# Interleaving the layer-0 modulation products with the mixer's gate projections

A Trainium2 kernel in Tile, reviewed for correctness before it was run.

## The reference

~~~python
import math
import jax, jax.numpy as jnp
from jax import lax
import numpy as np
D_MODEL = 1024
BATCH = 1
SEQ = 256
DEPTH = 2
GRID_W = 64
HEAD_DIM = 128
ATTN_WIDTH = D_MODEL
N_HEADS = ATTN_WIDTH // HEAD_DIM
N_KV_HEADS = 2
GROUP = N_HEADS // N_KV_HEADS
KV_WIDTH = N_KV_HEADS * HEAD_DIM
Q_BLOCK = 128
ROPE_THETA = 10000.0
ROPE_HALF = HEAD_DIM // 2
POOL_WINDOWS = (2, 4, 8, 16)
N_POOL_GROUPS = 4
POOL_WIDTH = D_MODEL // 2
POOL_GROUP_DIM = POOL_WIDTH // N_POOL_GROUPS
IN_COLS = ATTN_WIDTH + 2 * KV_WIDTH + POOL_WIDTH + 2 * D_MODEL
N_PEER_HEADS = 8
PEER_QUERY_DIM = 512
SUBKEY_DIM = PEER_QUERY_DIM // 2
N_KEYS = 128
N_EXPERTS = N_KEYS * N_KEYS
PEER_TOPK = 16
TOKEN_BLOCK = 128
N_ADA = 6
EPS = 1e-6
kernel_name = "hybrid_gqa_pool_peer_encoder"
def rms_norm(x, w):
    xf = x.astype(jnp.float32)
    y = xf * lax.rsqrt(jnp.mean(xf * xf, axis=-1, keepdims=True) + EPS)
    return (y * w.astype(jnp.float32)).astype(x.dtype)
def modulate(xn, shift, scale):
    return xn * (1.0 + scale[:, None, :]) + shift[:, None, :]
def axial_rope_angles(seq_len):
    rows = seq_len // GRID_W
    t = jnp.arange(rows * GRID_W)
    row = (t // GRID_W).astype(jnp.float32)
    col = (t % GRID_W).astype(jnp.float32)
    inv = 1.0 / (ROPE_THETA ** (jnp.arange(0, ROPE_HALF, 2, dtype=jnp.float32) / ROPE_HALF))
    return row[:, None] * inv, col[:, None] * inv
def rotate_half_dims(xh, ang):
    half = ROPE_HALF // 2
    cos = jnp.cos(ang)[None, :, None, :]
    sin = jnp.sin(ang)[None, :, None, :]
    xf = xh.astype(jnp.float32)
    x1, x2 = xf[..., :half], xf[..., half:]
    return jnp.concatenate([x1 * cos - x2 * sin, x2 * cos + x1 * sin], axis=-1).astype(xh.dtype)
def apply_axial_rope(x, ang_r, ang_c):
    return jnp.concatenate([rotate_half_dims(x[..., :ROPE_HALF], ang_r),
                            rotate_half_dims(x[..., ROPE_HALF:], ang_c)], axis=-1)
def blocked_bidirectional_gqa(q, k, v):
    B, S = q.shape[0], q.shape[1]
    nb = S // Q_BLOCK
    scale = 1.0 / math.sqrt(HEAD_DIM)
    qb = q.reshape(B, nb, Q_BLOCK, N_KV_HEADS, GROUP, HEAD_DIM).swapaxes(0, 1)
    def one_block(qblk):
        s = jnp.einsum('bqkgd,bskd->bkgqs', qblk, k).astype(jnp.float32) * scale
        p = jax.nn.softmax(s, axis=-1).astype(v.dtype)
        return jnp.einsum('bkgqs,bskd->bqkgd', p, v)
    ob = lax.map(one_block, qb)
    return ob.swapaxes(0, 1).reshape(B, S, N_HEADS * HEAD_DIM)
def multiscale_pool(u, pool_mix_w, pool_scale):
    B, S, _ = u.shape
    ug = u.reshape(B, S, N_POOL_GROUPS, POOL_GROUP_DIM).astype(jnp.float32)
    t = jnp.arange(S)
    outs = []
    for gi, w in enumerate(POOL_WINDOWS):
        xg = ug[:, :, gi, :]
        csum = jnp.concatenate([jnp.zeros((B, 1, POOL_GROUP_DIM), jnp.float32),
                                jnp.cumsum(xg, axis=1)], axis=1)
        lo = jnp.clip(t - w // 2, 0, S)
        hi = jnp.clip(t + w // 2, 0, S)
        cnt = (hi - lo).astype(jnp.float32)[None, :, None]
        outs.append((csum[:, hi] - csum[:, lo]) / cnt - xg)
    m = jnp.stack(outs, axis=2).astype(u.dtype)
    mixed = jnp.einsum('bsgc,gcd->bsgd', m, pool_mix_w).reshape(B, S, POOL_WIDTH)
    return mixed * pool_scale
def peer_ffn(xm, w_query, sub_keys, expert_u, expert_v):
    B, S, D = xm.shape
    nb = S // TOKEN_BLOCK
    xb = xm.reshape(B, nb, TOKEN_BLOCK, D).swapaxes(0, 1)
    def one_block(xblk):
        q = (xblk @ w_query).reshape(B, TOKEN_BLOCK, N_PEER_HEADS, 2, SUBKEY_DIM)
        s = jnp.einsum('bthpd,hpnd->bthpn', q, sub_keys).astype(jnp.float32)
        vals, idx = lax.top_k(s, PEER_TOPK)
        cand = (vals[..., 0, :, None] + vals[..., 1, None, :]).reshape(B, TOKEN_BLOCK, N_PEER_HEADS, PEER_TOPK * PEER_TOPK)
        cand_idx = (idx[..., 0, :, None] * N_KEYS + idx[..., 1, None, :]).reshape(B, TOKEN_BLOCK, N_PEER_HEADS, PEER_TOPK * PEER_TOPK)
        top_s, pos = lax.top_k(cand, PEER_TOPK)
        eidx = jnp.take_along_axis(cand_idx, pos, axis=-1)
        g = jax.nn.softmax(top_s, axis=-1).astype(xblk.dtype)
        u = expert_u[eidx]
        h = jnp.einsum('btd,bthkd->bthk', xblk, u)
        act = jax.nn.gelu(h, approximate=False) * g
        return jnp.einsum('bthk,bthkd->btd', act, expert_v[eidx])
    yb = lax.map(one_block, xb)
    return yb.swapaxes(0, 1).reshape(B, S, D)
def setup_inputs(seed: int = 0) -> dict:
    key = jax.random.key(seed)
    ks = jax.random.split(key, 20)
    f32 = jnp.float32
    nrm = lambda k, shape, s: (jax.random.normal(k, shape, f32) * s)
    return {
        "x": nrm(ks[0], (BATCH, SEQ, D_MODEL), 1.0),
        "c": nrm(ks[1], (BATCH, D_MODEL), 1.0),
        "ada_w": nrm(ks[2], (DEPTH, D_MODEL, N_ADA * D_MODEL), 0.5 * D_MODEL ** -0.5),
        "ada_b": nrm(ks[3], (DEPTH, N_ADA * D_MODEL), 0.01),
        "norm_mix_w": 1.0 + nrm(ks[4], (DEPTH, D_MODEL), 0.05),
        "w_in": nrm(ks[5], (DEPTH, D_MODEL, IN_COLS), D_MODEL ** -0.5),
        "q_norm_w": 1.0 + nrm(ks[6], (DEPTH, HEAD_DIM), 0.05),
        "k_norm_w": 1.0 + nrm(ks[7], (DEPTH, HEAD_DIM), 0.05),
        "w_attn_o": nrm(ks[8], (DEPTH, ATTN_WIDTH, D_MODEL), ATTN_WIDTH ** -0.5),
        "pool_mix_w": nrm(ks[9], (DEPTH, N_POOL_GROUPS, POOL_GROUP_DIM, POOL_GROUP_DIM), POOL_GROUP_DIM ** -0.5),
        "pool_scale": 1.0 + nrm(ks[10], (DEPTH, POOL_WIDTH), 0.05),
        "w_pool_o": nrm(ks[11], (DEPTH, POOL_WIDTH, D_MODEL), POOL_WIDTH ** -0.5),
        "w_out": nrm(ks[12], (DEPTH, D_MODEL, D_MODEL), D_MODEL ** -0.5),
        "norm_ffn_w": 1.0 + nrm(ks[13], (DEPTH, D_MODEL), 0.05),
        "w_query": nrm(ks[14], (DEPTH, D_MODEL, N_PEER_HEADS * PEER_QUERY_DIM), D_MODEL ** -0.5),
        "sub_keys": nrm(ks[15], (DEPTH, N_PEER_HEADS, 2, N_KEYS, SUBKEY_DIM), SUBKEY_DIM ** -0.5),
        "expert_u": nrm(ks[16], (DEPTH, N_EXPERTS, D_MODEL), D_MODEL ** -0.5),
        "expert_v": nrm(ks[17], (DEPTH, N_EXPERTS, D_MODEL), N_PEER_HEADS ** -0.5),
        "final_norm_w": 1.0 + nrm(ks[18], (D_MODEL,), 0.05),
    }
def reference(x, c, ada_w, ada_b, norm_mix_w, w_in, q_norm_w, k_norm_w, w_attn_o, pool_mix_w,
              pool_scale, w_pool_o, w_out, norm_ffn_w, w_query, sub_keys, expert_u, expert_v,
              final_norm_w):
    B, S, _ = x.shape
    ang_r, ang_c = axial_rope_angles(S)
    c_act = jax.nn.silu(c)
    splits = [ATTN_WIDTH, ATTN_WIDTH + KV_WIDTH, ATTN_WIDTH + 2 * KV_WIDTH,
              ATTN_WIDTH + 2 * KV_WIDTH + POOL_WIDTH, ATTN_WIDTH + 2 * KV_WIDTH + POOL_WIDTH + D_MODEL]
    for l in range(DEPTH):
        mod = c_act @ ada_w[l] + ada_b[l]
        sh1, sc1, g1, sh2, sc2, g2 = jnp.split(mod, N_ADA, axis=-1)
        xm = modulate(rms_norm(x, norm_mix_w[l]), sh1, sc1)
        proj = xm @ w_in[l]
        q, k, v, u_pool, ga, gp = jnp.split(proj, splits, axis=-1)
        q = rms_norm(q.reshape(B, S, N_HEADS, HEAD_DIM), q_norm_w[l])
        k = rms_norm(k.reshape(B, S, N_KV_HEADS, HEAD_DIM), k_norm_w[l])
        v = v.reshape(B, S, N_KV_HEADS, HEAD_DIM)
        q = apply_axial_rope(q, ang_r, ang_c).reshape(B, S, N_KV_HEADS, GROUP, HEAD_DIM)
        k = apply_axial_rope(k, ang_r, ang_c)
        attn = blocked_bidirectional_gqa(q, k, v) @ w_attn_o[l]
        pool = multiscale_pool(u_pool, pool_mix_w[l], pool_scale[l]) @ w_pool_o[l]
        merged = jax.nn.sigmoid(ga) * attn + jax.nn.sigmoid(gp) * pool
        x = x + g1[:, None, :] * (merged @ w_out[l])
        xf = modulate(rms_norm(x, norm_ffn_w[l]), sh2, sc2)
        x = x + g2[:, None, :] * peer_ffn(xf, w_query[l], sub_keys[l], expert_u[l], expert_v[l])
    return rms_norm(x, final_norm_w)
_drawn_inputs = setup_inputs
def setup_inputs(seed=0):
    import zlib
    import numpy as np
    out = dict(_drawn_inputs(seed))
    spreads = {}
    factors = {'ada_b': 4.011,
     'norm_mix_w': 3.816,
     'q_norm_w': 8.0,
     'k_norm_w': 8.0,
     'pool_scale': 4.168,
     'norm_ffn_w': 2.849}
    for name, (base, spread) in spreads.items():
        noise = np.random.default_rng([zlib.crc32(name.encode()), seed]).standard_normal(out[name].shape)
        drawn = base * np.exp(spread * noise) if base else spread * noise
        out[name] = __import__('jax').numpy.asarray(drawn.astype(out[name].dtype))
    for name, factor in factors.items():
        out[name] = (out[name] * factor).astype(out[name].dtype)
    return out
~~~

## The kernel before

This version read memory that it had not written, or went out of bounds:

~~~text
RuntimeError: Attempt to read data for sbuf tensor mods_99 (id: 14) accessed memory that's uninitialized
~~~

~~~python
from contextlib import ExitStack
import numpy as np
import concourse.bass as bass
import concourse.tile as tile
from concourse import mybir
from concourse._compat import with_exitstack
from concourse.masks import make_identity
F32 = mybir.dt.float32
F32R = mybir.dt.float32r
I32 = mybir.dt.int32
U32 = mybir.dt.uint32
AF = mybir.ActivationFunctionType
ALU = mybir.AluOpType
AX = mybir.AxisListType
P = 128
S = 256
D = 1024
NL = 2
NH = 8
NKV = 2
DH = 128
GRID_W = 64
WINDOWS = (2, 4, 8, 16)
PH = 8
NK = 128
K = 16
EPS = 1e-6
LOWEST = -3.4028234663852886e38
RUNS = [(a, K // (a + 1)) for a in range(K)]
NC = sum(n for _, n in RUNS)
TG = 4
NT = 2
@with_exitstack
def encoder_kernel(ctx, tc, x, c, ada_w, small, qkw, w_in1, w_in2, w_attn_o, mix_w, w_pool_o, w_out,
                   w_query, keys, expert_u, expert_v, band, rope, out, layers=NL):
    nc = tc.nc
    V, A, PE, G = nc.vector, nc.scalar, nc.tensor, nc.gpsimd
    const = ctx.enter_context(tc.tile_pool(name="const", bufs=1))
    half = ctx.enter_context(tc.tile_pool(name="half", bufs=2))
    raws = ctx.enter_context(tc.tile_pool(name="raws", bufs=4))
    wsp = ctx.enter_context(tc.tile_pool(name="wsp", bufs=2))
    xsp = ctx.enter_context(tc.tile_pool(name="xsp", bufs=1))
    hot = ctx.enter_context(tc.tile_pool(name="hot", bufs=2))
    tmp = ctx.enter_context(tc.tile_pool(name="tmp", bufs=1))
    psum = ctx.enter_context(tc.tile_pool(name="psum", bufs=2, space=bass.MemoryType.PSUM))
    def bank(tag):
        return psum.tile([P, 512], F32, name=tag, tag=tag, bufs=4 if tag == "y" else 2)
    def rawtile():
        return raws.tile([P, 1024], F32, name="raw", tag="raw")
    def split(src, shape):
        h = wsp.tile(shape, F32R, name="wh", tag="wh")
        lo = wsp.tile(shape, F32R, name="wl", tag="wl")
        A.activation(h, src, AF.Copy)
        V.tensor_tensor(lo, src, h.bitcast(F32), ALU.subtract)
        return h, lo
    def weights(src, shape):
        raw = rawtile()
        nc.sync.dma_start(raw, src)
        view = raw if len(shape) == 2 else raw.rearrange("p (a b) -> p a b", b=shape[2])
        if len(shape) == 4:
            view = raw.rearrange("p (a b c) -> p a b c", b=shape[2], c=shape[3])
        return split(view, shape)
    def mm3(acc, l, r, first, last):
        PE.matmul(acc, l[0], r[0], start=first, stop=False)
        PE.matmul(acc, l[0], r[1], start=False, stop=False)
        PE.matmul(acc, l[1], r[0], start=False, stop=last)
    def transposed_product(src, xs, chunks, acc):
        wt = weights(src, [P, 8, P])
        for dc in range(chunks):
            mm3(acc, (wt[0][:, dc], wt[1][:, dc]), (xs[0][:, dc], xs[1][:, dc]), dc == 0, dc == chunks - 1)
    xT = const.tile([P, 8, S], F32, name="xT")
    nc.sync.dma_start(xT, x)
    c_b = const.tile([P, D], F32, name="c_b")
    nc.sync.dma_start(c_b, bass.AP(tensor=c.tensor, offset=c.offset, ap=[[0, P], [1, D]]))
    smalls = const.tile([P, small.shape[1]], F32, name="smalls")
    G.dma_start(smalls, small)
    qkw_b = const.tile([P, NL, 2, DH], F32, name="qkw_b")
    G.dma_start(qkw_b, bass.AP(tensor=qkw.tensor, offset=qkw.offset, ap=[[0, P], [1, NL * 2 * DH]]))
    ident = const.tile([P, P], F32, name="ident")
    make_identity(nc, ident)
    mean_w = const.tile([P, P], F32, name="mean_w")
    V.memset(mean_w, 1.0 / D)
    iota = const.tile([P, P], F32, name="iota")
    G.iota(iota, pattern=[[1, P]], base=0, channel_multiplier=0, allow_small_or_imprecise_dtypes=True)
    ada_b = smalls[:, 0:96].rearrange("p (l m) -> p l m", l=NL)
    nmix = smalls[:, 96:112].rearrange("p (l m) -> p l m", l=NL)
    nffn = smalls[:, 112:128].rearrange("p (l m) -> p l m", l=NL)
    nfin = smalls[:, 128:136]
    pscale = smalls[:, 136:144].rearrange("p (l m) -> p l m", l=NL)
    sig = rawtile()
    A.activation(sig, c_b, AF.Sigmoid)
    V.tensor_tensor(c_b, c_b, sig, ALU.mult)
    mods = const.tile([P, NL, 48], F32, name="mods")
    scaled = const.tile([P, NL, 2, 8], F32, name="scaled")
    def ada(l, m):
        raw = rawtile()
        nc.sync.dma_start(raw, ada_w[l, m])
        V.scalar_tensor_tensor(raw, raw, 1.0, c_b, op0=ALU.mult, op1=ALU.mult,
                               accum_out=mods[:, l, m:m + 1])
    def ada_end(l, m):
        V.tensor_tensor(mods[:, l, m:m + 8], mods[:, l, m:m + 8], ada_b[:, l, m:m + 8], ALU.add)
    def ada_scale(l, which):
        w = (nmix, nffn)[which]
        V.scalar_tensor_tensor(scaled[:, l, which], mods[:, l, 24 * which + 8:24 * which + 16], 1.0, w[:, l],
                               op0=ALU.add, op1=ALU.mult)
    def rstd_of(r, v, t):
        V.tensor_scalar(v, v, EPS, None, op0=ALU.add)
        A.activation(r, v, AF.Sqrt)
        V.reciprocal(r, r)
        V.tensor_tensor(t, r, r, ALU.mult)
        V.tensor_tensor(t, t, v, ALU.mult)
        V.tensor_scalar(t, t, -0.5, 1.5, op0=ALU.mult, op1=ALU.add)
        V.tensor_tensor(r, r, t, ALU.mult)
    def rstd_cols(space):
        acc = bank("mm")
        for q in range(2):
            sq = space[:, 1024 * q:1024 * q + 1024].rearrange("p (a b) -> p a b", b=S)
            A.activation(sq, xT[:, 4 * q:4 * q + 4], AF.Square)
            for k in range(4):
                PE.matmul(acc[:, :S], mean_w, sq[:, k], start=(q == 0 and k == 0), stop=(q == 1 and k == 3))
        v, r, t = (space[:, 2048 + 256 * k:2304 + 256 * k] for k in range(3))
        V.tensor_copy(v, acc[:, :S])
        rstd_of(r, v, t)
        return r
    def xpair():
        return (xsp.tile([P, 8, S], F32R, name="xh", tag="xh"), xsp.tile([P, 8, S], F32R, name="xl", tag="xl"))
    def modulated(l, which, space):
        r = rstd_cols(space)
        xs = xpair()
        for dc in range(8):
            xn = space[:, 2816 + 256 * (dc % 2):3072 + 256 * (dc % 2)]
            V.scalar_tensor_tensor(xn, xT[:, dc], scaled[:, l, which, dc:dc + 1], r, op0=ALU.mult, op1=ALU.mult)
            sh = mods[:, l, 24 * which + dc:24 * which + dc + 1]
            A.activation(xs[0][:, dc], xn, AF.Identity, bias=sh)
            V.scalar_tensor_tensor(xs[1][:, dc], xn, sh, xs[0][:, dc].bitcast(F32), op0=ALU.add, op1=ALU.subtract)
        return xs
    def mixer(l, arena, parts):
        f = lambda a, b: arena[:, a * 256:b * 256]
        proj = f(0, 16).rearrange("p (t c) -> p t c", t=NT)
        gates = f(16, 32).rearrange("p (c t) -> p c t", t=S)
        qkT = f(32, 42).rearrange("p (h t) -> p h t", t=S)
        roped = f(42, 52).rearrange("p (t c) -> p t c", t=NT)
        probs = [f(52 + 2 * i, 54 + 2 * i).rearrange("p (a s) -> p a s", s=S) for i in range(2)]
        pTs = [f(56 + 2 * i, 58 + 2 * i).rearrange("p (a s) -> p a s", s=S) for i in range(2)]
        scr = [f(60 + 2 * i, 62 + 2 * i) for i in range(2)]
        pf = lambda a, b: parts[:, a * 256:b * 256].rearrange("p (c t) -> p c t", t=S)
        o = (pf(0, 8), pf(8, 16))
        mixed = (pf(16, 20), pf(20, 24))
        merged = (pf(24, 32), pf(32, 40))
        xs = modulated(l, 0, arena[:, 32 * 256:48 * 256])
        def columns(cg):
            accs = [bank("y") for _ in range(NT)]
            for dp in range(4):
                wt = weights(w_in1[l, cg, dp], [P, 2, 512])
                for tt in range(NT):
                    for d in range(2):
                        dc = 2 * dp + d
                        ts = slice(tt * P, tt * P + P)
                        mm3(accs[tt], (xs[0][:, dc, ts], xs[1][:, dc, ts]), (wt[0][:, d], wt[1][:, d]),
                            dc == 0, dc == 7)
            for tt in range(NT):
                A.activation(proj[:, tt, cg * 512:cg * 512 + 512], accs[tt], AF.Copy)
        ropes = rawtile()
        nc.sync.dma_start(ropes[:, :512], rope)
        ropes = ropes[:, :512].rearrange("p (t q d) -> p t q d", t=NT, q=2)
        tabs = tmp.tile([P, 1024], F32, name="tabs", tag="misc").rearrange("p (w t q d) -> p w t q d", w=2, t=NT, q=2)
        for w in range(2):
            wv = qkw_b[:, l, w]
            for tt in range(NT):
                V.tensor_tensor(tabs[:, w, tt, 0], ropes[:, tt, 0], wv, ALU.mult)
                for a in range(2):
                    for b in range(2):
                        lo = a * 64 + b * 32
                        sw = a * 64 + (1 - b) * 32
                        V.tensor_tensor(tabs[:, w, tt, 1, lo:lo + 32], ropes[:, tt, 1, lo:lo + 32],
                                        wv[:, sw:sw + 32], ALU.mult)
        ssq = tmp.tile([P, NT, 10], F32, name="ssq", tag="ssq")
        rr = tmp.tile([P, NT, 10], F32, name="rr", tag="rr")
        nrt = tmp.tile([P, NT, 10], F32, name="nrt", tag="nrt")
        def head_norms(h0, n):
            for tt in range(NT):
                for h in range(h0, h0 + n):
                    A.activation(roped[:, tt, h * DH:h * DH + DH], proj[:, tt, h * DH:h * DH + DH], AF.Square, accum_out=ssq[:, tt, h:h + 1])
            s, r = ssq[:, :, h0:h0 + n], rr[:, :, h0:h0 + n]
            V.tensor_scalar(s, s, 1.0 / DH, None, op0=ALU.mult)
            rstd_of(r, s, nrt[:, :, h0:h0 + n])
        def roping(h0, n, w):
            for tt in range(NT):
                src = proj[:, tt, h0 * DH:(h0 + n) * DH]
                if w:
                    for h in range(n):
                        V.tensor_scalar(src[:, h * DH:h * DH + DH], src[:, h * DH:h * DH + DH],
                                        rr[:, tt, h0 + h:h0 + h + 1], None, op0=ALU.mult)
                dst = roped[:, tt, h0 * DH:(h0 + n) * DH]
                hv = lambda a: a.rearrange("p (h d) -> p h d", d=DH)
                cosb = tabs[:, w, tt, 0][:, None, :].to_broadcast([P, n, DH])
                V.tensor_tensor(hv(dst), hv(src), cosb, ALU.mult)
                t = scr[tt][:, :n * DH]
                q4 = lambda a: a.rearrange("p (h a b e) -> p h a b e", a=2, b=2, e=32)
                sn = tabs[:, w, tt, 1].rearrange("p (a b e) -> p a b e", a=2, b=2)
                for b in range(2):
                    V.tensor_tensor(q4(t)[:, :, :, b], q4(src)[:, :, :, 1 - b],
                                    sn[:, :, b][:, None].to_broadcast([P, n, 2, 32]), ALU.mult)
                V.tensor_tensor(dst, dst, t, ALU.add)
        def turn(h0, n):
            for h in range(h0, h0 + n, 2):
                tp = bank("g").rearrange("p (h t) -> p h t", t=S)
                for k in range(2):
                    for tt in range(NT):
                        PE.transpose(tp[:, k, tt * P:tt * P + P], roped[:, tt, (h + k) * DH:(h + k + 1) * DH], ident)
                V.tensor_copy(qkT[:, h:h + 2], tp)
        columns(2)
        columns(0)
        head_norms(8, 2)
        roping(8, 2, 1)
        columns(1)
        head_norms(0, 4)
        roping(0, 4, 0)
        columns(3)
        turn(8, 2)
        head_norms(4, 4)
        roping(4, 4, 0)
        turn(0, 4)
        def gate_tiles(c0):
            acc = bank("mm").rearrange("p (a t) -> p a t", t=S)
            for k in range(2):
                transposed_product(w_in2[l, c0 + k], xs, 8, acc[:, k])
            A.activation(gates[:, c0:c0 + 2], acc, AF.Sigmoid)
        scale = DH ** -0.5
        rqs = tmp.tile([P, NT, 8], F32, name="rqs", tag="rqs")
        nrqs = tmp.tile([P, NT, 8], F32, name="nrqs", tag="nrqs")
        mx = tmp.tile([P, NT, 8], F32, name="mx", tag="mx")
        den = tmp.tile([P, NT, 8], F32, name="den", tag="den")
        def attend(h):
            kv = h // (NH // NKV)
            acc = bank("y").rearrange("p (a s) -> p a s", s=S)
            for tt in range(NT):
                PE.matmul(acc[:, tt], qkT[:, h, tt * P:tt * P + P], qkT[:, NH + kv], start=True, stop=True)
            V.tensor_reduce(mx[:, :, h], acc, AX.X, ALU.max)
            V.tensor_tensor(mx[:, :, h], mx[:, :, h], nrqs[:, :, h], ALU.mult)
            p = probs[h % 2]
            for tt in range(NT):
                A.activation(p[:, tt], acc[:, tt], AF.Exp, bias=mx[:, tt, h:h + 1], scale=rqs[:, tt, h:h + 1],
                             accum_out=den[:, tt, h:h + 1])
            V.reciprocal(den[:, :, h], den[:, :, h])
            for tt in range(NT):
                V.tensor_scalar(p[:, tt], p[:, tt], den[:, tt, h:h + 1], None, op0=ALU.mult)
            tp = bank("g").rearrange("p (a t) -> p a t", t=S)
            for sc in range(2):
                for tt in range(NT):
                    PE.transpose(tp[:, sc, tt * P:tt * P + P], p[:, tt, sc * P:sc * P + P], ident)
            pT = pTs[h % 2]
            A.activation(pT, tp, AF.Copy)
            ov = bank("y")[:, :S]
            for sc in range(2):
                v0 = 1280 + kv * DH
                PE.matmul(ov, proj[:, sc, v0:v0 + DH], pT[:, sc], start=sc == 0, stop=sc == 1)
            A.activation(o[0][:, h], ov, AF.Copy)
            V.tensor_tensor(o[1][:, h], ov, o[0][:, h].bitcast(F32), ALU.subtract)
        gate_tiles(0)
        gate_tiles(2)
        V.tensor_scalar(rqs, rr[:, :, :8], scale, None, op0=ALU.mult)
        V.tensor_scalar(nrqs, rr[:, :, :8], -scale, None, op0=ALU.mult)
        turn(4, 4)
        for h in range(NH):
            if h < 6:
                gate_tiles(4 + 2 * h)
            attend(h)
        bands = rawtile()
        bands2 = rawtile()
        mw = rawtile()
        nc.sync.dma_start(bands, band[0])
        nc.sync.dma_start(bands2, band[1])
        nc.sync.dma_start(mw[:, :512], mix_w[l])
        mT = f(60, 64).rearrange("p (g t) -> p g t", t=S)
        for g2 in range(2):
            acc = bank("mm").rearrange("p (a t) -> p a t", t=S)
            for k in range(2):
                g = 2 * g2 + k
                for sc in range(2):
                    b = (bands, bands2)[sc]
                    PE.matmul(acc[:, k], proj[:, sc, 1536 + g * P:1536 + g * P + P], b[:, g * S:g * S + S],
                              start=sc == 0, stop=sc == 1)
            V.tensor_copy(mT[:, 2 * g2:2 * g2 + 2], acc)
        for g2 in range(2):
            acc = bank("mm").rearrange("p (a t) -> p a t", t=S)
            for k in range(2):
                g = 2 * g2 + k
                PE.matmul(acc[:, k], mw[:, g * P:g * P + P], mT[:, g], start=True, stop=True)
            for k in range(2):
                g = 2 * g2 + k
                ps = pscale[:, l, g:g + 1]
                A.activation(mixed[0][:, g], acc[:, k], AF.Copy, scale=ps)
                V.scalar_tensor_tensor(mixed[1][:, g], acc[:, k], ps, mixed[0][:, g].bitcast(F32),
                                       op0=ALU.mult, op1=ALU.subtract)
        for c2 in range(4):
            pacc = bank("y").rearrange("p (a t) -> p a t", t=S)
            wt = weights(w_pool_o[l, c2], [P, 2, 4, P])
            for k in range(2):
                for g in range(4):
                    mm3(pacc[:, k], (wt[0][:, k, g], wt[1][:, k, g]), (mixed[0][:, g], mixed[1][:, g]), g == 0, g == 3)
            aacc = bank("mm").rearrange("p (a t) -> p a t", t=S)
            for k in range(2):
                transposed_product(w_attn_o[l, 2 * c2 + k], o, 8, aacc[:, k])
            cs = slice(2 * c2, 2 * c2 + 2)
            gs = slice(8 + 2 * c2, 8 + 2 * c2 + 2)
            ga, gp = gates[:, cs], gates[:, gs]
            V.tensor_tensor(gp, pacc, gp, ALU.mult)
            V.tensor_tensor(ga, aacc, ga, ALU.mult)
            V.tensor_tensor(ga, ga, gp, ALU.add)
            A.activation(merged[0][:, cs], ga, AF.Copy)
            V.tensor_tensor(merged[1][:, cs], ga, merged[0][:, cs].bitcast(F32), ALU.subtract)
        for c2 in range(4):
            acc = bank("mm").rearrange("p (a t) -> p a t", t=S)
            for k in range(2):
                ct = 2 * c2 + k
                transposed_product(w_out[l, ct], merged, 8, acc[:, k])
            for k in range(2):
                ct = 2 * c2 + k
                V.scalar_tensor_tensor(xT[:, ct], acc[:, k], mods[:, l, 16 + ct:17 + ct], xT[:, ct],
                                       op0=ALU.mult, op1=ALU.add)
    def top16(vals, idx, src, spare):
        V.max(vals[:, 0:8], src)
        V.match_replace(spare, vals[:, 0:8], src, LOWEST)
        V.max(vals[:, 8:16], spare)
        V.max_index(idx[:, 0:8], vals[:, 0:8], src)
        V.max_index(idx[:, 8:16], vals[:, 8:16], spare)
    def peer(l, arena, extra):
        f = lambda a, b: arena[:, a * 256:b * 256]
        vals = f(16, 18).rearrange("p (t h q k) -> p t h q k", t=NT, h=PH, q=2)
        idx = f(18, 20).bitcast(U32).rearrange("p (t h q k) -> p t h q k", t=NT, h=PH, q=2)
        idxf = f(20, 22).rearrange("p (g q k) -> p g q k", q=2, k=K)
        cand = arena[:, 24 * 256:24 * 256 + 16 * NC].rearrange("p (g n) -> p g n", n=NC)
        code = arena[:, 28 * 256:28 * 256 + 16 * NC].rearrange("p (g n) -> p g n", n=NC)
        spares = [arena[:, (32 + i) * 256:(32 + i) * 256 + NC] for i in range(2)]
        tops = f(34, 35).rearrange("p (g k) -> p g k", k=K)
        pos = f(35, 36).bitcast(U32).rearrange("p (g k) -> p g k", k=K)
        posf = f(36, 37).rearrange("p (g k) -> p g k", k=K)
        ecode = f(37, 38).rearrange("p (g k) -> p g k", k=K)
        wts = f(38, 39).rearrange("p (g k) -> p g k", k=K)
        eint = f(39, 40).bitcast(I32)
        iint = f(40, 41).bitcast(I32)
        jint = f(41, 42).bitcast(I32)
        ijf = f(42, 44).rearrange("p (q g) -> p q g", q=2)
        ohs = [arena[:, (44 + 4 * i) * 256:(44 + 4 * i) * 256 + K * NC].rearrange("p (k n) -> p k n", n=NC)
               for i in range(2)]
        red = f(52, 53)[:, :16]
        xs = modulated(l, 1, arena[:, 48 * 256:])
        igj = tmp.tile([P, 1024], F32, name="igj", tag="misc")[:, :3 * S].rearrange("p (a t) -> p a t", a=3)
        def first_tops(h):
            ss = f(8 + 2 * (h % 2), 10 + 2 * (h % 2)).rearrange("p (t q n) -> p t q n", t=NT, q=2)
            for tt in range(NT):
                for q in range(2):
                    spare = f(12 + q, 13 + q)[:, :NK]
                    top16(vals[:, tt, h, q], idx[:, tt, h, q], ss[:, tt, q], spare)
                    yield
        queue = []
        def work(n=1):
            while n and queue:
                try:
                    next(queue[0])
                    n -= 1
                except StopIteration:
                    queue.pop(0)
        for h in range(PH):
            qT = f(4 * (h % 2), 4 * (h % 2) + 4).rearrange("p (c t) -> p c t", t=S)
            kt = rawtile()
            nc.sync.dma_start(kt[:, :512], keys[l, h])
            for c2 in range(2):
                acc = bank("mm").rearrange("p (a t) -> p a t", t=S)
                for k in range(2):
                    transposed_product(w_query[l, 4 * h + 2 * c2 + k], xs, 8, acc[:, k])
                A.activation(qT[:, 2 * c2:2 * c2 + 2], acc, AF.Copy)
                work(2)
            sacc = bank("g").rearrange("p (t q n) -> p t q n", t=NT, q=2)
            for tt in range(NT):
                for q in range(2):
                    for dc in range(2):
                        PE.matmul(sacc[:, tt, q], qT[:, 2 * q + dc, tt * P:tt * P + P],
                                  kt[:, (2 * q + dc) * P:(2 * q + dc + 1) * P], start=dc == 0, stop=dc == 1)
            ss = f(8 + 2 * (h % 2), 10 + 2 * (h % 2)).rearrange("p (t q n) -> p t q n", t=NT, q=2)
            A.activation(ss, sacc, AF.Copy)
            queue.append(first_tops(h))
        def fill(dst, first, second):
            off = 0
            for a, n in RUNS[:5]:
                V.tensor_tensor(dst[:, :, off:off + n], first[:, :, a:a + 1].to_broadcast([P, 16, n]),
                                second[:, :, 0:n], ALU.add)
                off += n
            V.tensor_tensor(dst[:, :, off:off + 6].rearrange("p g (a b) -> p g a b", b=2),
                            first[:, :, 5:8][:, :, :, None].to_broadcast([P, 16, 3, 2]),
                            second[:, :, 0:2][:, :, None, :].to_broadcast([P, 16, 3, 2]), ALU.add)
            off += 6
            V.tensor_tensor(dst[:, :, off:off + 8], first[:, :, 8:16],
                            second[:, :, 0:1].to_broadcast([P, 16, 8]), ALU.add)
        def routing():
            gv = lambda a: a.rearrange("p t h q k -> p (t h) q k")
            V.tensor_copy(idxf, gv(idx))
            V.tensor_scalar(idxf[:, :, 0], idxf[:, :, 0], float(NK), None, op0=ALU.mult)
            yield
            fill(cand, gv(vals)[:, :, 0], gv(vals)[:, :, 1])
            yield
            fill(code, idxf[:, :, 0], idxf[:, :, 1])
            yield
            for g in range(16):
                top16(tops[:, g], pos[:, g], cand[:, g], spares[g % 2])
                yield
            V.tensor_copy(posf, pos)
            V.tensor_tensor(wts, tops, tops[:, :, 0:1].to_broadcast([P, 16, K]), ALU.subtract)
            A.activation(wts, wts, AF.Exp)
            V.tensor_reduce(red, wts, AX.X, ALU.add)
            V.reciprocal(red, red)
            V.tensor_tensor(wts, wts, red[:, :, None].to_broadcast([P, 16, K]), ALU.mult)
            yield
            for g in range(16):
                oh = ohs[g % 2]
                V.tensor_tensor(oh, posf[:, g][:, :, None].to_broadcast([P, K, NC]),
                                iota[:, None, :NC].to_broadcast([P, K, NC]), ALU.is_equal)
                yield
                V.tensor_tensor(oh, oh, code[:, g][:, None, :].to_broadcast([P, K, NC]), ALU.mult)
                yield
                V.tensor_reduce(ecode[:, g], oh, AX.X, ALU.add)
                yield
            V.tensor_copy(eint, ecode.rearrange("p g k -> p (g k)"))
            V.tensor_scalar(iint, eint, 7, None, op0=ALU.arith_shift_right)
            V.tensor_scalar(jint, eint, NK - 1, None, op0=ALU.bitwise_and)
            V.tensor_copy(ijf[:, 0], iint)
            V.tensor_copy(ijf[:, 1], jint)
            for tt in range(NT):
                tp = bank("g")[:, :3 * P].rearrange("p (a t) -> p a t", a=3)
                for n, src in enumerate((ijf[:, 0], ijf[:, 1], wts.rearrange("p g k -> p (g k)"))):
                    PE.transpose(tp[:, n], src[:, tt * P:tt * P + P], ident)
                V.tensor_copy(igj[:, :, tt * P:tt * P + P], tp)
            yield
        queue.append(routing())
        def gating(hb, i0):
            n = 64
            for t0 in range(0, S, 2 * TG):
                gp = bank("g").rearrange("p (t i) -> p t i", i=n)
                for u in range(2):
                    ts = slice(t0 + u * TG, t0 + u * TG + TG)
                    ql = hot.tile([P, TG, NK], F32, name="ql", tag="ql")
                    pl = hot.tile([P, TG, n], F32, name="pl", tag="pl")
                    V.tensor_tensor(ql, iota[:, None, :].to_broadcast([P, TG, NK]),
                                    igj[:, 1, ts][:, :, None].to_broadcast([P, TG, NK]), ALU.is_equal)
                    V.tensor_tensor(pl, iota[:, None, i0:i0 + n].to_broadcast([P, TG, n]),
                                    igj[:, 0, ts][:, :, None].to_broadcast([P, TG, n]), ALU.is_equal)
                    V.tensor_tensor(pl, pl, igj[:, 2, ts][:, :, None].to_broadcast([P, TG, n]), ALU.mult)
                    for t in range(TG):
                        PE.matmul(gp[:, u * TG + t], ql[:, t], pl[:, t], start=True, stop=True)
                    yield
                hv = hb[:, :, t0:t0 + 2 * TG]
                V.tensor_tensor(hv, gp.rearrange("p t i -> p i t"), hv, ALU.mult)
            yield
        hbs = []
        for hf in range(2):
            hb = half.tile([P, 64, S], F32, name="hb", tag="half")
            hbs.append(hb)
            for i2 in range(32):
                acc = bank("mm").rearrange("p (a t) -> p a t", t=S)
                for k in range(2):
                    transposed_product(expert_u[l, 64 * hf + 2 * i2 + k], xs, 8, acc[:, k])
                    work(2 if hf == 0 else 1)
                A.activation(hb[:, 2 * i2:2 * i2 + 2], acc, AF.Gelu)
            work(100000)
            queue.append(gating(hb, 64 * hf))
        xs = xpair()
        accs = [bank("y") for _ in range(4)]
        for i in range(128):
            hb = hbs[i // 64]
            if i == 64:
                work(100000)
                queue.extend(extra)
            if i % 2 == 0:
                sl = slice(i % 8, i % 8 + 2)
                src = hb[:, i % 64:i % 64 + 2]
                A.activation(xs[0][:, sl], src, AF.Copy)
                V.tensor_tensor(xs[1][:, sl], src, xs[0][:, sl].bitcast(F32), ALU.subtract)
            wt = weights(expert_v[l, i], [P, D])
            for tt in range(NT):
                ts = slice(tt * P, tt * P + P)
                for p, w in ((0, 0), (0, 1), (1, 0)):
                    for d2 in range(2):
                        PE.matmul(accs[2 * tt + d2], xs[p][:, i % 8, ts], wt[w][:, d2 * 512:d2 * 512 + 512],
                                  start=(i == 0 and p == 0 and w == 0), stop=(i == 127 and p == 1))
            work(1)
        work(100000)
        ys = []
        for tt in range(NT):
            y = rawtile()
            for d2 in range(2):
                A.activation(y[:, d2 * 512:d2 * 512 + 512], accs[2 * tt + d2], AF.Copy)
            ys.append(y)
        for c2 in range(4):
            tp = bank("mm").rearrange("p (a t) -> p a t", t=S)
            for k in range(2):
                for tt in range(NT):
                    ct = 2 * c2 + k
                    PE.transpose(tp[:, k, tt * P:tt * P + P], ys[tt][:, ct * P:ct * P + P], ident)
            for k in range(2):
                ct = 2 * c2 + k
                V.scalar_tensor_tensor(xT[:, ct], tp[:, k], mods[:, l, 40 + ct:41 + ct], xT[:, ct],
                                       op0=ALU.mult, op1=ALU.add)
    def ada_all(l, ms):
        for m in ms:
            for k in range(8):
                ada(l, 8 * m + k)
                yield
            ada_end(l, 8 * m)
            if m % 3 == 1:
                ada_scale(l, m // 3)
            yield
    for _ in ada_all(0, (1, 0)):
        pass
    for l in range(layers):
        parts = half.tile([P, 64 * S], F32R, name="parts", tag="half")
        arena = half.tile([P, 64 * S], F32, name="arena", tag="half")
        mixer(l, arena, parts)
        if l == 0:
            for _ in ada_all(0, (2, 4, 3, 5)):
                pass
        peer(l, arena, [ada_all(l + 1, (1, 0, 2, 4, 3, 5))] if l + 1 < layers else [])
    last = half.tile([P, 64 * S], F32, name="last", tag="half")
    r = rstd_cols(last)
    for dc in range(8):
        fin = last[:, 4096 + S * dc:4096 + S * dc + S]
        V.scalar_tensor_tensor(fin, xT[:, dc], nfin[:, dc:dc + 1], r, op0=ALU.mult, op1=ALU.mult)
        nc.sync.dma_start(out[:, dc], fin)
def _tables():
    t = np.arange(S)
    band = np.zeros((4, S, S), np.float32)
    for g, w in enumerate(WINDOWS):
        lo, hi = np.clip(t - w // 2, 0, S), np.clip(t + w // 2, 0, S)
        for i in range(S):
            band[g, lo[i]:hi[i], i] = np.float32(1.0) / np.float32(hi[i] - lo[i])
            band[g, i, i] -= np.float32(1.0)
    band = band.reshape(4, 2, P, S).transpose(1, 2, 0, 3).reshape(2, P, 4 * S)
    inv = np.float32(1.0) / (np.float32(10000.0) ** (np.arange(0, 64, 2, dtype=np.float32) / np.float32(64)))
    ang = [(t // GRID_W).astype(np.float32)[:, None] * inv, (t % GRID_W).astype(np.float32)[:, None] * inv]
    cos = np.concatenate([np.cos(ang[0])] * 2 + [np.cos(ang[1])] * 2, axis=1)
    sin = np.concatenate([-np.sin(ang[0]), np.sin(ang[0]), -np.sin(ang[1]), np.sin(ang[1])], axis=1)
    rope = np.stack([cos, sin], axis=1).astype(np.float32).reshape(NT, P, 2, DH).transpose(1, 0, 2, 3)
    return band, rope
def _columns(w):
    n, d, c = w.shape
    return w.reshape(n, d // P, P, c // P, P).transpose(0, 3, 2, 1, 4)
def _arrays(x, c, ada_w, ada_b, norm_mix_w, w_in, q_norm_w, k_norm_w, w_attn_o, pool_mix_w, pool_scale, w_pool_o,
            w_out, norm_ffn_w, w_query, sub_keys, expert_u, expert_v, final_norm_w):
    band, rope = _tables()
    per_p = lambda a: a.reshape(-1, P).T
    small = np.concatenate([per_p(ada_b), per_p(norm_mix_w), per_p(norm_ffn_w), per_p(final_norm_w),
                            per_p(pool_scale)], axis=1)
    arrays = {
        "x": x.reshape(S, 8, P).transpose(2, 1, 0),
        "c": c,
        "ada_w": ada_w.transpose(0, 2, 1).reshape(NL, 48, P, D),
        "small": small,
        "qkw": np.stack([q_norm_w, k_norm_w], axis=1),
        "w_in1": w_in[:, :, :2048].reshape(NL, 4, 2, P, 4, 512).transpose(0, 4, 1, 3, 2, 5).reshape(NL, 4, 4, P, 1024),
        "w_in2": _columns(w_in[:, :, 2048:]).reshape(NL, 16, P, 1024),
        "w_attn_o": _columns(w_attn_o).reshape(NL, 8, P, 1024),
        "mix_w": pool_mix_w.transpose(0, 2, 1, 3).reshape(NL, P, 512),
        "w_pool_o": _columns(w_pool_o).reshape(NL, 4, 2, P, 512).transpose(0, 1, 3, 2, 4).reshape(NL, 4, P, 1024),
        "w_out": _columns(w_out).reshape(NL, 8, P, 1024),
        "w_query": _columns(w_query).reshape(NL, 32, P, 1024),
        "keys": sub_keys.reshape(NL, PH, 2, NK, 2, P).transpose(0, 1, 5, 2, 4, 3).reshape(NL, PH, P, 512),
        "expert_u": expert_u.reshape(NL, P, NK, 8, P).transpose(0, 1, 4, 3, 2).reshape(NL, P, P, 1024),
        "expert_v": expert_v.reshape(NL, P, NK, D),
        "band": band,
        "rope": rope.reshape(P, 512),
    }
    return {f"in_{n}_dram": np.ascontiguousarray(a) for n, a in arrays.items()}
def kernel(**inputs):
    import concourse.bacc as _bacc
    from concourse.bass_utils import run_bass_kernel_spmd as _run
    nc = _bacc.Bacc("TRN2", target_bir_lowering=False, num_devices=1)
    arrays = _arrays(**{n: np.asarray(a) for n, a in inputs.items()})
    args = [nc.dram_tensor(n, a.shape, mybir.dt.from_np(a.dtype), kind="ExternalInput").ap() for n, a in arrays.items()]
    args.append(nc.dram_tensor("out_0_dram", (P, 8, S), F32, kind="ExternalOutput").ap())
    with tile.TileContext(nc) as tc:
        encoder_kernel(tc, *args)
    r = _run(nc, [arrays], core_ids=[0])
    got = r.results[0]["out_0_dram"]
    return np.ascontiguousarray(got.transpose(2, 1, 0)).reshape(1, S, D)
~~~

## The change

The adaptive-modulation vectors of layer 0 that the first two mixer inputs do not need (gate 1, scale 2, shift 2, gate 2) are now produced inside the mixer by a generator. Each gate-projection tile advances that generator by two steps, so weight loads and VectorE reductions run beside the gate matmuls. The generator is drained after the attention heads, so every modulation value is in `mods` before the output projection's residual update and before the PEER block. Layer 1 receives an empty iterator, because its vectors are already produced during layer 0's expert stage.

~~~diff
--- before.py
+++ after.py
@@ -133,9 +133,9 @@
             sh = mods[:, l, 24 * which + dc:24 * which + dc + 1]
             A.activation(xs[0][:, dc], xn, AF.Identity, bias=sh)
             V.scalar_tensor_tensor(xs[1][:, dc], xn, sh, xs[0][:, dc].bitcast(F32), op0=ALU.add, op1=ALU.subtract)
         return xs
-    def mixer(l, arena, parts):
+    def mixer(l, arena, parts, side):
         f = lambda a, b: arena[:, a * 256:b * 256]
         proj = f(0, 16).rearrange("p (t c) -> p t c", t=NT)
         gates = f(16, 32).rearrange("p (c t) -> p c t", t=S)
         qkT = f(32, 42).rearrange("p (h t) -> p h t", t=S)
@@ -224,8 +224,10 @@
         def gate_tiles(c0):
             acc = bank("mm").rearrange("p (a t) -> p a t", t=S)
             for k in range(2):
                 transposed_product(w_in2[l, c0 + k], xs, 8, acc[:, k])
+                for _ in range(2):
+                    next(side, None)
             A.activation(gates[:, c0:c0 + 2], acc, AF.Sigmoid)
         scale = DH ** -0.5
         rqs = tmp.tile([P, NT, 8], F32, name="rqs", tag="rqs")
         nrqs = tmp.tile([P, NT, 8], F32, name="nrqs", tag="nrqs")
@@ -265,8 +267,10 @@
         for h in range(NH):
             if h < 6:
                 gate_tiles(4 + 2 * h)
             attend(h)
+        for _ in side:
+            pass
         bands = rawtile()
         bands2 = rawtile()
         mw = rawtile()
         nc.sync.dma_start(bands, band[0])
@@ -514,12 +518,9 @@
         pass
     for l in range(layers):
         parts = half.tile([P, 64 * S], F32R, name="parts", tag="half")
         arena = half.tile([P, 64 * S], F32, name="arena", tag="half")
-        mixer(l, arena, parts)
-        if l == 0:
-            for _ in ada_all(0, (2, 4, 3, 5)):
-                pass
+        mixer(l, arena, parts, ada_all(0, (2, 4, 3, 5)) if l == 0 else iter(()))
         peer(l, arena, [ada_all(l + 1, (1, 0, 2, 4, 3, 5))] if l + 1 < layers else [])
     last = half.tile([P, 64 * S], F32, name="last", tag="half")
     r = rstd_cols(last)
     for dc in range(8):
~~~

## The check

The check is the build for the chip, then a run in the instruction-level simulator with its race detector on. The run must end, and the outputs must be finite and agree with the reference within bounds. The ways it can end:

A. it passes
B. a data race: two accesses to the same memory (SBUF, PSUM or DRAM) that nothing orders, a PSUM bank conflict among them
C. a semaphore race: a wait that different increments can meet, or an increment or clear that is not ordered with a wait and can change what the wait sees
D. deadlock or hang: instructions wait on each other for ever, whether the build finds the cycle, the simulator stops, or the run times out
E. NaN or inf turns up in an output or on the way
F. wrong values: finite, but they differ from the reference by more than the check allows
G. a read of memory that was never written or still holds another tile's data, or an access out of bounds
H. the build refuses the kernel: no space, an operand or instruction that the hardware rules do not allow, or a check of the builder such as low-precision accumulation
I. the chip stops the program with an error

## The review, before the run

**Order of writes and reads in `mods`.** This deserves the first look, since the earlier version read `mods` unwritten. The mixer's residual reads `mods[:, l, 16 + ct:17 + ct]`, chunk m=2. Earlier, m=2 was emitted only after the mixer returned.

Now `ada_all(0, (2, 4, 3, 5))` yields 4 × (8 + 1) = 36 times. `gate_tiles` is called 2 + 6 = 8 times, with 2 products per call and 2 `next` calls per product, so 32 steps are taken. `for _ in side: pass` runs the remaining steps, including the last `ada_end`, before the pool and output stages. Chunk m=2 is complete after 9 steps.

The other consumers also follow the drain:
- `scaled[:, 0, 1]` is written by `ada_scale(l, m // 3)` at m=4, from columns 32:40.
- Shift 2 is columns 24:32 (m=3).
- Gate 2 is columns 40:48 (m=5).

Chunks 1 and 0 precede the loop. Every column of layer 0 is therefore written before it is read.

**Layer 1.** `next(side, None)` on an empty iterator is harmless. All six chunks come through `extra`: 54 yields, advanced by `work(1)` from i=64 and flushed by the final `work(100000)`.

**Slots of `raw` (4).** The side work holds one raw tile per step, and the weight raw is free after its split. The largest set held is `bands`, `bands2`, `mw`, which is three, and it starts after the drain. In the PEER heads `kt` is held while the weight raws turn over in the other three slots. Program order is a feasible slot schedule.

**PSUM.** The side work uses none. The tags take 4 + 2 + 2 = 8 banks. Two products share one `mm` bank with `start=True` each, but the first is finished before the second clears the bits. The Trainium skill's PSUM page says only bits are cleared, not data. The four `accs` groups each own a bank, start once at i=0 and stay open; gating uses `g`.

**`half` (2 slots).** `hb` for hf=0 takes the slot of `parts`, whose last readers are the `w_out` products. `hb` for hf=1 needs `arena`. Routing, its last user, takes 69 yields plus 4 left from `first_tops(7)`, against 128 steps and a flush.

**PEER, which the earlier run did not reach.**
- `ss` alternates by head, and all four tops of head h are emitted during head h+1, before h+2 overwrites.
- The candidate count is 36 + 6 + 8 = 50, which covers every pair with (a+1)(b+1) ≤ 16. `cand` and `code` use 800 of 1024 columns.
- Transposed `igj` rows are (head, k) and columns are tokens. `gp` becomes [j, token, i], which matches `hb[j, i, t]`.
- Gating of half 0 is flushed before the expert-value stage. Gating of half 1 is flushed at `if i == 64`.
- `xs` columns cycle by `i % 8`, written in pairs before use.

**Layouts.** `ada_w`, `w_in1`, `_columns`, `keys`, `expert_u` and `band` were each traced to their operands and agree. The final output transpose inverts the input's.

**Accumulator outputs.** `accum_out=mods[:, l, m:m + 1]` needs overwrite semantics. `ssq` and `den` are used the same way on ScalarE without a clear. The earlier message is already explained by the m=2 read.

**Numerics.** Three-pass float32r products keep the low part. The rsqrt has a Newton step. Softmax subtracts the maximum. The Q and K norms are scaled by 8 each, giving logits with a spread near 64, which magnifies rounding. Top-16 choices can flip near ties, but such flips carry small weights. `Gelu` must be the exact form.

**Space.** About 204 KiB per partition by tag. The change adds no tile.

**Least trusted place:** the layer-1 routing, where small upstream errors meet a discrete selection. Nothing there shows a systematic fault.

Chances: A 0.77, B 0.02, C 0.01, D 0.02, E 0.02, F 0.09, G 0.04, H 0.02, I 0.01.

Forecast: A

## The result

The version passed the check.

## Why

**Gate 1 before the residual.** The earlier run stopped with "Attempt to read data for sbuf tensor mods_99 (id: 14) accessed memory that's uninitialized". In that code the mixer's last loop reads `mods[:, l, 16 + ct:17 + ct]`, which is chunk m=2. For layer 0, chunk 2 was emitted only by `ada_all(0, (2, 4, 3, 5))`, after `mixer(l, arena, parts)` had returned. No other read of `mods` in layer 0 came before its write in code order. A write that comes later in the code can at most be held behind the read, so no synchronisation could repair that.

Now `next(side, None)` runs in `gate_tiles`: 8 calls × 2 products × 2 steps = 32 steps. Each chunk takes 9 steps, eight products and then `ada_end`. Chunk 2 is complete, bias included, after step 9, well before the `w_out` loop, so the read now follows a write.

**The rest of the list.**
- Steps 10 to 18 make m=4 and call `ada_scale(0, 1)`.
- Steps 19 to 27 make m=3.
- Steps 28 to 32 make the first five columns of m=5, columns 40 to 44.
- `for _ in side:` then runs the last four steps: columns 45 to 47 and the `ada_end` for all eight.

Without that drain, PEER's `mods[:, l, 40 + ct:41 + ct]` would read three unwritten columns and five without their bias. That variant was not run. Putting m=2 last in the tuple and dropping the drain would have brought back the unwritten gate 1 columns (not run).

**Layer 1.** Its iterator is empty, so `next(side, None)` returns at once. Its six chunks come through `extra` during layer 0's expert stage: 54 steps against 64 calls of `work(1)` from i=64. The final `work(100000)` is a safety net.

**Buffers the new interleaving touches.** Each step of eight in a chunk takes one `raw` tile of four, uses it in one VectorE instruction and lets it go. The weight tile before it is free once `split` has read it. The drain stands before `bands`, `bands2` and `mw`, so no side step competes with those three. `c_b` lies in `const` and is not written after the SiLU.

The side steps use no PSUM. They may fall between the two products of a gate bank, but they leave that bank's accumulation alone. The second product's start clears only bits, as the Trainium skill's PSUM page states, and the first product has already finished.

**PEER.** The earlier run stopped at the `mods` read, and nothing shows PEER running before. This pass covers it. Routing and the last head need 69 + 4 = 73 steps and get 128 before the flush, so `arena` has no reader left when the second `hb` needs its slot. Half 1 of the gating is flushed at `if i == 64`, before its first read.

**What the evidence does not settle.** The earlier message names the tensor but no column, so chunk 2 is identified from code order. No run leaves out the drain alone, and the margin of the comparison is not shown.

## On a chip

The Trainium skill's page "ScalarE: Activation LUTs" gives measured exp errors up to 165 ULP for inputs in [1,2) and a loose budget for sqrt (`rstd_of` follows its sqrt with a Newton step). How near the candidates lie to ties on this input is not shown, so agreement on a chip remains open.

## The review in hindsight

The review was right, and the step that decided it was the count "32 steps are taken" against 36, joined to "Chunk m=2 is complete after 9 steps". It also placed PEER's reads of the remaining chunks after the drain. `ada_scale(0, 1)`, which it listed among them, reads chunk 4 at step 18, before the drain but after the columns it needs.

One suspicion was closed too lightly. It wrote that `accum_out` "needs overwrite semantics" and then that "The earlier message is already explained by the m=2 read". An accumulator that added to the old content of `mods` would have read unwritten memory too and could have raised the same message. The message alone therefore did not separate the two. This pass does: `accum_out=mods[:, l, m:m + 1]` is unchanged and nothing clears `mods` first.

A smaller point is that layer 1's chunks do not depend on the final flush, since 54 steps fit in 64 calls.

## What to carry to other kernels

When work is moved into a generator that other code advances, count its steps, count the calls that advance it, and find the line that drains the rest. Then place each consumer in code order against the step that writes its data, including any finishing step such as a bias add. Tile's automatic synchronisation orders a read after a write only if the write is issued first in program order, which generators can make differ from the order of the source lines. When an error names a tensor but no element, list every instruction that could read it unwritten before settling on one.
